# A change to a kernel

A Trainium2 kernel in raw Bass. Each change is traced through the code before it is run; then its result is given, and at the end why.

## The inputs

From the reference program:

~~~python
D_MODEL = 2048
BATCH = 1
SEQ = 256
DEPTH = 2
CHUNK = 64
HEAD_DIM = 64
ROPE_THETA = 10000.0
EPS = 1e-6
NEG_INF = -1e30
A_HEADS = 8
A_BACK = 8
REL_CLIP = 128
A_WIDTH = A_HEADS * HEAD_DIM
B_HEADS = 16
B_KV_HEADS = 2
B_GROUP = B_HEADS // B_KV_HEADS
WINDOW = 128
B_BACK = WINDOW // CHUNK - 1
B_WIDTH = B_HEADS * HEAD_DIM
B_KV_WIDTH = B_KV_HEADS * HEAD_DIM
C_HEADS = 4
C_DIM = HEAD_DIM
C_VDIM = 2 * HEAD_DIM
C_WIDTH = C_HEADS * C_VDIM
Q_BLOCK = 128
MIX_WIDTH = A_WIDTH + B_WIDTH + C_WIDTH
IN_COLS = [A_WIDTH, A_WIDTH, A_WIDTH, B_WIDTH, B_KV_WIDTH, B_KV_WIDTH, C_WIDTH, C_WIDTH, C_WIDTH]
IN_WIDTH = sum(IN_COLS)
D_FF = 4 * D_MODEL
kernel_name = "hybrid_chunk_streaming_encoder"
_drawn_inputs = setup_inputs
def setup_inputs(seed: int = 0) -> dict:
    key = jax.random.key(seed)
    ks = jax.random.split(key, 20)
    f32 = jnp.float32
    def nrm(k, shape, scale):
        return jax.random.normal(k, shape, f32) * scale
    def gain(k, shape):
        return 1.0 + 0.02 * jax.random.normal(k, shape, f32)
    L = DEPTH
    return {
        "x": jax.random.normal(ks[0], (BATCH, SEQ, D_MODEL), f32),
        "norm1_g": gain(ks[1], (L, D_MODEL)),
        "w_in": nrm(ks[2], (L, D_MODEL, IN_WIDTH), D_MODEL ** -0.5),
        "a_qnorm_g": gain(ks[3], (L, HEAD_DIM)),
        "a_knorm_g": gain(ks[4], (L, HEAD_DIM)),
        "a_rel_bias": nrm(ks[5], (L, A_HEADS, 2 * REL_CLIP + 1), 0.1),
        "b_qnorm_g": gain(ks[6], (L, HEAD_DIM)),
        "b_knorm_g": gain(ks[7], (L, HEAD_DIM)),
        "b_sinks": nrm(ks[8], (L, B_HEADS), 0.5),
        "c_qnorm_g": gain(ks[9], (L, C_DIM)),
        "c_knorm_g": gain(ks[10], (L, C_DIM)),
        "c_lambda_q1": nrm(ks[11], (L, C_DIM), 0.1),
        "c_lambda_k1": nrm(ks[12], (L, C_DIM), 0.1),
        "c_lambda_q2": nrm(ks[13], (L, C_DIM), 0.1),
        "c_lambda_k2": nrm(ks[14], (L, C_DIM), 0.1),
        "c_subln_g": gain(ks[15], (L, C_VDIM)),
        "w_out": nrm(ks[16], (L, MIX_WIDTH, D_MODEL), MIX_WIDTH ** -0.5),
        "norm2_g": gain(ks[17], (L, D_MODEL)),
        "w_up": nrm(ks[18], (L, D_MODEL, D_FF), D_MODEL ** -0.5),
        "w_down": nrm(ks[19], (L, D_FF, D_MODEL), D_FF ** -0.5),
    }
def setup_inputs(seed=0):
    import zlib
    import numpy as np
    out = dict(_drawn_inputs(seed))
    spreads = {}
    factors = {'norm1_g': 3.223,
     'a_qnorm_g': 8.0,
     'a_knorm_g': 8.0,
     'a_rel_bias': 6.883,
     'b_qnorm_g': 8.0,
     'b_knorm_g': 8.0,
     'b_sinks': 8.0,
     'c_qnorm_g': 5.85,
     'c_knorm_g': 5.398,
     'c_lambda_q1': 4.092,
     'c_lambda_q2': 3.028,
     'c_lambda_k2': 2.67,
     'c_subln_g': 6.217}
    for name, (base, spread) in spreads.items():
        noise = np.random.default_rng([zlib.crc32(name.encode()), seed]).standard_normal(out[name].shape)
        drawn = base * np.exp(spread * noise) if base else spread * noise
        out[name] = __import__('jax').numpy.asarray(drawn.astype(out[name].dtype))
    for name, factor in factors.items():
        out[name] = (out[name] * factor).astype(out[name].dtype)
    return out
~~~

## The kernel

This version passes the check below. Parts that the changes do not touch are left out, as marked.

~~~python
from contextlib import ExitStack
import concourse.bass as bass
import numpy as np
from concourse import mybir
F32 = mybir.dt.float32
F32R = mybir.dt.float32r
I32 = mybir.dt.int32
ALU = mybir.AluOpType
ACT = mybir.ActivationFunctionType
AX_X = mybir.AxisListType.X
P = 128
D = 2048
SEQ = 256
DEPTH = 2
CHUNK = 64
HD = 64
EPS = 1e-6
MASKED = -8e30
RT = SEQ // P
KT = D // P
IN_W = 4352
D_FF = 4 * D
CW = 512
REL = 128
RB = 2 * REL + 1
EXT = 384
PROJ = [("Cq", 2816, 512), ("Ck", 3328, 512), ("Cv", 3840, 512), ("Bkv", 2560, 256), ("Bq0", 1536, 512),
        ("Bq1", 2048, 512), ("Aq", 0, 512), ("Ak", 512, 512), ("Av", 1024, 512)]
NPROJ = len(PROJ)
UPC = 8
QK = [0, 1, 3, 4, 5, 6, 7]
ROPED = [0, 1, 3, 4, 5]
PU = NPROJ * UPC
PAIRS_CB, PAIRS_A = [6, 7, 2, 3, 4, 5], [0, 1]
OUT = ([(c, k) for c in (0, 1) for k in PAIRS_CB] + [(c, k) for k in PAIRS_A for c in (0, 1)]
       + [(c, k) for c in (2, 3) for k in PAIRS_CB + PAIRS_A])
OUT_LAST = {c: PU + max(i for i, u in enumerate(OUT) if u[0] == c) for c in range(4)}
UP0 = PU + len(OUT)
LOOP0 = UP0 + 32
LOOPS, LOOP_UNITS = 3, 64
DOWN3 = LOOP0 + LOOPS * LOOP_UNITS
UNITS = DOWN3 + 32
AHEAD = 4
RAWS = 8
FIRST_LOADS = 4
CHUNKS = NPROJ + 4 + 4 + 4 * LOOPS + 2
EVICTIONS = [(CHUNKS - 1) // 2, CHUNKS // 2]
LOOP_EVICTIONS = 2
PAIR_UNITS = 32
KPS = 8
# ... lines 51 to 66 stand in the diff
POOL_SCALES = {61: 6, 69: 7}
JOBS = 32
PAIRS = JOBS // 2
PAIR_AT = {**{25 + 4 * h: h for h in range(4)}, **{49 + 2 * n: 4 + n for n in range(8)}, **{71 + 2 * n: 12 + n for n in range(4)}}
EXPS = {s + 1: n for s, n in PAIR_AT.items()}
SCORES_AT = {s - (7 <= n <= 12 or n == 15): n for s, n in PAIR_AT.items()}
COMBINE = {s + 3: n for s, n in PAIR_AT.items() if n < 4}
WEIGHT = {s + (1 if n == 4 else 2): n for s, n in PAIR_AT.items() if n >= 4}
EXPS_FIRST = [s for s, n in EXPS.items() if n == 4]
FILLS = 28
PROBS_T = {**{s + 5: n for s, n in PAIR_AT.items() if n < 4},
           **{s + 3 + m: 2 * n - 4 + m for s, n in PAIR_AT.items() if n >= 4 for m in range(2)}}
VALUES = {s + (7 if n < 4 else 7 if n == 11 else 5): n for s, n in PAIR_AT.items()}
MIXES = len(VALUES)
POST_C = {46: 0, 50: 1}
T_USE = {**{n + 3: ("x1", 5 + n) for n in range(3)}, 14: ("qk", 0, 0), 15: ("qk", 0, 1), 23: ("qk", 1, 0), 24: ("qk", 1, 1),
         39: ("qk", 3, 0), 46: ("qk", 4, 0), 47: ("qk", 4, 1), 53: ("qk", 5, 0), 55: ("qk", 5, 1), 57: ("mixC", 6),
         59: ("qk", 6, 0), 61: ("qk", 6, 1), 65: ("mixC", 7), 67: ("qk", 7, 0), 69: ("qk", 7, 1)}
for _c in range(4):
    for _n in range(2):
        T_USE[OUT_LAST[_c] + 2 + 2 * _n + (3 if _c == 1 else 0)] = ("x2", 2 * _c + _n)
for _n in range(4):
    T_USE[DOWN3 + 22 + 2 * _n] = ("x1", _n)
T_USE[DOWN3 + 29] = ("x1", 4)
T_STEPS = sorted(T_USE)
T_NUMBER = {s: n for n, s in enumerate(T_STEPS)}
T_USES = len(T_STEPS)
T_BEFORE = 6
PANEL_STEPS = [s for s in T_STEPS if T_USE[s][0] != "qk"]
PANEL_NUMBER = {s: n for n, s in enumerate(PANEL_STEPS)}
PANELS = len(PANEL_STEPS)
PANELS_BEFORE = 5
PANEL_OF_MIX = {T_USE[s][1]: n for n, s in enumerate(PANEL_STEPS) if T_USE[s][0] == "mixC"}
FIRST_X2 = min(n for n, s in enumerate(PANEL_STEPS) if T_USE[s][0] == "x2")
NORM_AT = {11: (0, 1), 13: (0, 0), 20: (1, 1), 22: (1, 0), 38: (3, 0), 45: (4, 0), 46: (4, 1), 52: (5, 0), 54: (5, 1),
           58: (6, 0), 60: (6, 1), 66: (7, 0), 68: (7, 1)}
NORMS = list(NORM_AT.values())
ROPES = [(0, 0), (1, 0), (3, 0), (3, 1), (4, 0), (4, 1), (5, 0), (5, 1)]
STATS_AT = {8 * c + 7 + 1: c for c in QK}
STATS_EARLY = (56, 64)
EARLY_PANELS = [s for s in PANEL_STEPS if s < UPC]
FIRST_HI = {**{s: [s + 3] for s in range(6)}, 6: [9, 10], 7: [11]}
FIRST_SPLITS = {**{s: [s + 2] for s in range(6)}, 6: [8, 9], 7: [10, 11]}
EXPS_X1, EXPS_X2 = 0, {OUT_LAST[c] + 1: c for c in range(4)}
EXPS_X1_LATE = {DOWN3 + 22 + 2 * c: c for c in range(3)}
G1, G1_NEXT, G2, A_GAIN, SUBLN, NLAM, SINK, NSINK, ONE, PARS = 0, 16, 32, 48, 49, 50, 51, 67, 83, 84
R_G1, R_G2, R_AQ, R_AK, R_SUB, ROWS = 0, 32, 64, 66, 68, 70
C_ID, C_MASK, C_MASKB, C_COS, C_SIN, CONSTS = 0, 128, 384, 640, 704, 768
def sliding(j):
    return 8 <= j < 24
def width(j):
    return 2 * P if sliding(j) else 3 * P
CONST_COS = P
# ... lines 120 to 129 left out
def encoder(nc, x_in, norm1_g, w_in, a_qnorm_g, a_knorm_g, a_rel_bias, b_qnorm_g, b_knorm_g, b_sinks, c_qnorm_g,
            c_knorm_g, c_lambda_q1, c_lambda_k1, c_lambda_q2, c_lambda_k2, c_subln_g, w_out, norm2_g, w_up, w_down,
            consts, out):
    with ExitStack() as ctx:
# ... lines 134 to 174 left out
            s_raw = mlp_only.enter_context(nc.sbuf_tensor("s_raw", [P, 2, 4, P], F32))
        rope_c = sb("rope_c", [P, 4, RT, HD])
# ... lines 177 to 247 left out
        dve_chain, pool_chain = sem("dve_chain"), sem("pool_chain")
# ... lines 249 to 256 left out
        extra_raw, extra_cast, extra_done = sem("extra_raw"), sem("extra_cast"), sem("extra_done")
# ... lines 258 to 260 left out
        s_raw_ready, s_hi_ready, s_done = sem("s_raw_ready"), sem("s_hi_ready"), sem("s_done")
        diag_ready, scale_ready, scale_copied = sem("diag_ready"), sem("scale_ready"), sem("scale_copied")
        H_CHUNKS = 16
        class Place:
# ... lines 265 to 269 left out
            def unit(self, u):
                return self.at(UNITS, u, LOOP_UNITS)
# ... lines 272 to 280 left out
        def has_own_lo(pl, u):
            return pl.unit(u) % UNITS in SUMMED_PAIR
        def lo_of(pl, u):
            return lo_own[:, :, :] if has_own_lo(pl, u) else w_lo[:, u % AHEAD, :, :]
        def mlp_steps(first, kinds):
            s, n = first, {UP0: 13, LOOP0: 17, TAIL: 17 + 4 * LOOPS}[first]
            for kind in kinds:
                if kind in ("pair", "first"):
                    for d in range(2 if kind == "pair" else 1):
                        for m in range(2 * KPS):
                            yield s, "pair", None, d, m, None
# ... lines 292 to 304 left out
        def layer_steps(eng, l, do_mix, do_mlp):
# ... lines 306 to 310 left out
            for i in range(LOOPS):
                for st in mlp_steps(LOOP0, ["pair", "up"]):
                    do_mlp(Place(l, i), *st)
            for st in mlp_steps(LOOP0, ["first"]):
                do_mlp(Place(l, LOOPS), *st)
# ... lines 316 to 324 left out
        def late_chunk(s, part, c, k, lag):
            if part == "up":
                if k == lag and c > 0:
                    return c - 1, (c - 1) + (0 if s < LOOP0 else 4)
                return None
            if c == 0 and k == lag:
                return 3, 3 if s < DOWN3 else 3 + 4 * LOOPS
            return None
        def pair_at(pl, u):
            w = u - LOOP0 + LOOP_UNITS * (pl.i or 0)
            if 0 <= w < TAIL - LOOP0 and w % LOOP_UNITS < PAIR_UNITS:
                return w // LOOP_UNITS, w % PAIR_UNITS // (2 * KPS), w % (2 * KPS)
            return None
        def seven_at(pl, u):
            at = pair_at(pl, u)
            if at is None or at[2] // 2 not in SEVEN_AT[at[1]]:
                return None
            turn, d, m = at
            return m % 2, pl.l * SEVENS + turn * TURN_SEVENS + d * len(SEVEN_AT[0]) + SEVEN_AT[d].index(m // 2)
# ... lines 344 to 347 left out
        def sevens_after(pl, d):
            return pl.l * SEVENS + pl.i * TURN_SEVENS + sum(len(SEVEN_AT[e]) for e in range(d + 1))
        def k_blocks(kp):
            return 8 * (kp // 4) + kp % 4, 8 * (kp // 4) + kp % 4 + 4
        def sums_made(pl, s, part, c, k, lag):
            if part == "up" and c == 2 and k == lag:
                return 0, pl.l * 2 * TURNS + 2 * (0 if s < LOOP0 else pl.i + 1)
            if part == "pair" and c == 0 and k == lag:
                return 1, pl.l * 2 * TURNS + 2 * pl.i + 1
# ... lines 357 to 362 left out
        def used(pl, s):
            return pl.l < DEPTH - 1 or s < DOWN3
# ... lines 365 to 369 left out
        def _(sp):
# ... lines 371 to 409 left out
            def load_up(pl, u, c, k):
                i = 0 if pl.i is None else pl.i
                col = (c + (0 if u < LOOP0 else 4)) * CW + i * (4 * CW)
                load(pl, u, w_up, D_FF, pl.l * (D * D_FF) + k * 2 * P * D_FF + col, CW)
            def load_down(pl, u, c, k):
                row = LOOPS * D + k * 2 * P
                load(pl, u, w_down, D, pl.l * (D_FF * D) + row * D + c * CW, CW)
            def load_pair(pl, u, turn, d, m):
                raw_is_free(pl, u)
                row = turn * D + k_blocks(ORDER[d][m // 2])[m % 2] * P
                sp.dma_start(raw_ring[:, u % RAWS, :, :].rearrange("p j n -> p (j n)"),
                             bass.AP(w_down.tensor, pl.l * (D_FF * D) + row * D + d * 2 * CW, [[D, P], [1, 2 * CW]])).then_inc(raw_loaded[u % RAWS], 16)
            def mlp(pl, s, part, buf, c, k, n):
# ... lines 423 to 425 left out
                elif part == "pair" and pl.i == LOOPS:
                    load_down(pl, u, 2, u - LOOP0 - 2 * KPS)
                elif part == "pair":
                    load_up(pl, u, 0, u - LOOP0 - PAIR_UNITS)
                elif part == "up":
# ... lines 431 to 461 left out
        def _(pe):
# ... lines 463 to 489 left out
            def up_unit(pl, u, k, chunk):
                slot, p, bank = u % AHEAD, chunk % 2, up_banks(chunk)
                if k == 0:
                    pe.wait_ge(evicted[p], pl.evictions(chunk))
                if k == 0 and pl.i is not None and chunk == 18:
                    pe.wait_ge(pair_out, pl.l * LOOPS + pl.i + 1)
                pe.wait_ge(hi_ready, pl.unit(u + 1))
                tiles = [(2 * k + j, f, slot, j) for j in range(2) for f in range(4)]
                for kt, f, w, j in tiles:
                    both = xt_both[:, kt, :, :].rearrange("p h q -> p (h q)")
                    if kt == 0 and pl.i is not None and chunk == 17:
                        pe.wait_ge(x_back, moves(pl, 1) + f + 1)
                    pe.matmul(bank[:, f, :], w_hi[:, w, j, f * P:(f + 1) * P], both, start=kt == 0, stop=False, skip_group_check=True)
                unit_is_split(pl, u)
                for kt, f, w, j in tiles:
                    mm = pe.matmul(bank[:, f, 0:SEQ], w_lo[:, w, j, f * P:(f + 1) * P], xt[0][:, kt, :], start=False,
                                   stop=kt == KT - 1, skip_group_check=True)
                mm.then_inc(unit_done, 1)
            def three(bank, a, w, first, hold=None):
                (a_hi, a_lo), (b_hi, b_lo) = a, w
                pe.matmul(bank, a_hi, b_hi, start=first, stop=False, skip_group_check=True)
                pe.matmul(bank, a_lo, b_hi, start=False, stop=False, skip_group_check=True)
                if hold is not None:
                    hold()
                return pe.matmul(bank, a_hi, b_lo, start=False, stop=True, skip_group_check=True)
            def h_tile(kt, r):
                return [t[:, kt, r * P:(r + 1) * P] for t in ht]
            def w_tile(u, h):
                return [t[:, u % AHEAD, h, :] for t in (w_hi, w_lo)]
            def quarter(r, h):
                return psum[:, {(1, 1): 4, (0, 0): 5, (0, 1): 6, (1, 0): 7}[r, h], :]
            QUARTERS = [(1, 1), (0, 0), (0, 1), (1, 0)]
            def pair_steps(pl, s, d, m):
                kp, half = ORDER[d][m // 2], m % 2
                a, b = k_blocks(kp)
                if d == 0 and m in (0, KPS):
                    pe.wait_ge(h_done, pl.at(H_CHUNKS, 2 + 2 * (m // KPS), 4))
                if m // 2 in SEVEN_AT[d]:
                    if not half:
                        seven_products(pl, s, d, kp, a, b)
                else:
                    pe.wait_ge(hi_ready, pl.unit(s + 1))
                    kt = b if half else a
                    for n, (r, h) in enumerate(QUARTERS):
                        if m == 0:
                            pe.wait_ge(x_banked, moves(pl, d) + n + 1)
                        for t in h_tile(kt, r):
                            pe.matmul(quarter(r, h), t, w_hi[:, s % AHEAD, h, :], start=False, stop=False, skip_group_check=True)
                    unit_is_split(pl, s)
                    for r, h in QUARTERS:
                        mm = pe.matmul(quarter(r, h), h_tile(kt, r)[0], lo_of(pl, s)[:, h, :], start=False, stop=True, skip_group_check=True)
                    mm.then_inc(unit_done, 1)
            def seven_products(pl, s, d, kp, a, b):
                first, last = kp == SEVEN[0], kp == KPS - 1
                _, number = seven_at(pl, s)
# ... lines 545 to 551 stand in the diff
                def s_tile(n):
                    if kp == EXTRA:
                        return [t[:, n, :] for t in (extra_hi, extra_lo)]
                    return [t[:, SEVEN.index(kp), n, :] for t in (s_hi, s_lo)]
                def own():
                    if first and d == 1:
                        pe.wait_ge(totals_out, pl.l * TURNS + pl.i + 1)
                    pe.wait_ge(hi_ready, pl.unit(s + 1))
                    three(psum[:, 0, :], h_tile(a, 0), w_tile(s, 0), first, lambda: unit_is_split(pl, s))
                    three(psum[:, 1, :], s_tile(0), w_tile(s, 1), first).then_inc(unit_done, 2 if swap else 1)
                def quarters():
                    pe.wait_ge(hi_ready, pl.unit(s + 2))
                    mm = three(quarter(0, 0), h_tile(b, 0), w_tile(s + 1, 0), False, lambda: unit_is_split(pl, s + 1))
                    if last:
                        mm.then_inc(pair_done, 1)
                    mm = three(quarter(0, 1), s_tile(3), w_tile(s + 1, 1), False)
                    if last:
                        mm.then_inc(pair_done, 1)
                    elif not swap:
                        mm.then_inc(unit_done, 1)
                if swap:
                    quarters()
                    own()
                else:
                    own()
                    quarters()
                products = [(quarter(1, 0), h_tile(b, 1), 2, False), (psum[:, 2, :], s_tile(1), 1, first), (psum[:, 3, :], s_tile(2), 0, first)]
                pe.wait_ge(t_hi_ready, number + 1)
                if last:
                    bank, of, t, _ = products.pop(0)
                    mm = three(bank, of, [t_hi[:, t, :], t_lo[:, t, :]], False, lambda: pe.wait_ge(t_lo_ready, number + 1))
                    mm.then_inc(pair_done, 1)
                for bank, (a_hi, a_lo), t, start in products:
                    pe.matmul(bank, a_hi, t_hi[:, t, :], start=start, stop=False, skip_group_check=True)
                    pe.matmul(bank, a_lo, t_hi[:, t, :], start=False, stop=False, skip_group_check=True)
                pe.wait_ge(t_lo_ready, number + 1)
                for bank, (a_hi, a_lo), t, start in products:
                    mm = pe.matmul(bank, a_hi, t_lo[:, t, :], start=False, stop=True, skip_group_check=True)
                mm.then_inc(sevens_done, 1)
            def warm(n):
                for _ in range(n):
                    pe.transpose(ps_rows[:, 0:P], ident, ident)
            def transposes(blocks, bank=ps_t):
                for n, b in enumerate(blocks):
                    mm = pe.transpose(bank[:, n * P:(n + 1) * P], b, ident)
                mm.then_inc(t_ready, 1)
            def x_panel(k):
                return [x[:, r, kt * P:(kt + 1) * P] for kt in (2 * k, 2 * k + 1) for r in range(RT)]
            def use_t(pl, s):
                use = T_USE[s]
                if use[0] == "qk":
                    c = use[1]
                    pe.wait_ge(normed, pl.at(len(NORMS), NORMS.index(use[1:]) + 1))
# ... lines 605 to 720 left out
            def mlp(pl, s, part, buf, c, k, n):
                if part == "up":
                    if s < LOOP0 and c == 0:
# ... lines 724 to 737 left out
                elif part == "pair":
                    pair_steps(pl, s, c, k)
                else:
                    if k == 0 and c == 2:
                        pe.wait_ge(x_back, (pl.l + 1) * BANK_MOVES - 2)
                    if k == 0 and c == 3:
                        pe.wait_ge(totals_out, (pl.l + 1) * TURNS)
# ... lines 745 to 766 left out
        def _(act):
            def split_hi(pl, u, cols=CW):
                act.wait_ge(raw_loaded[u % RAWS], pl.at(16 * UNITS // RAWS, 16 * (u // RAWS + 1), 16 * LOOP_UNITS // RAWS))
# ... lines 770 to 785 left out
            def negate_ahead(pl, u):
                act.wait_ge(raw_loaded[u % RAWS], pl.at(16 * UNITS // RAWS, 16 * (u // RAWS + 1), 16 * LOOP_UNITS // RAWS))
                layer, v = divmod(pl.unit(u), UNITS)
                n = SUMMED_PAIR.index(v)
                if n or layer:
                    act.wait_ge(unit_done, (layer if n else layer - 1) * UNITS + SUMMED_PAIR[n - 1] + 1 + AHEAD)
                act.activation(lo_own[:, :, :], raw_ring[:, u % RAWS, :, :], ACT.Copy, scale=-1.0).then_inc(lo_negated, 1)
            QUARTERS = [(1, 1), (0, 0), (0, 1), (1, 0)]
            def x_to_bank(pl, turn, d, n):
                first = pl.l * BANK_MOVES + 8 * turn + 4 * d
                if d:
                    act.wait_ge(x_back, first - 4 + n + 1)
                    if turn:
                        act.wait_ge(pair_out, pl.l * LOOPS + turn)
# ... lines 800 to 803 left out
            def bank_to_x(pl, s, d, n):
                if n == 0:
                    act.wait_ge(unit_done, pl.unit(s + 1 + AHEAD))
                else:
                    act.wait_ge(pair_done, pl.at(LOOPS * 6 + 3, 3 * d + n, 6))
# ... lines 809 to 878 left out
                    act.copy(ht[0][:, n % 12, :], ps_v[:, 0:SEQ]).then_inc(pair_hi, 1)
            def mix(pl, s):
                u = s + AHEAD
                if pl.l == 0 and s == 18:
                    tables()
                if s - 1 in PANEL_NUMBER and s - 1 not in EARLY_PANELS:
                    hi_of_panel(pl, s - 1)
                if s in EARLY_PANELS:
                    hi_of_panel(pl, s)
                if pl.l == 0 and s < 3:
                    hi_of_panel(pl, None, 2 + s)
                if s in EXPS_FIRST:
                    for m in range(2):
                        exponentials(pl, 2 * EXPS[s] + m)
                if pl.l == 0 and s in FIRST_HI:
                    for v in FIRST_HI[s]:
                        split_hi(pl, v)
                else:
                    split_hi(pl, u, PROJ[u // UPC][2] if u < PU else CW)
                if pl.l == 0 and s < 4:
                    square_x(pl, 0, s, 2 * s if s else None, [(x_loaded[2 * s], 16), (x_loaded[2 * s + 1], 16)])
                if pl.l and s == EXPS_X1:
                    square_x(pl, 0, 3, pl.at(16, 6), [(evicted[0], pl.at(EVICTIONS[0], 1))])
                if s in EXPS_X2:
                    c = EXPS_X2[s]
                    square_x(pl, 1, c, pl.at(16, 8 + 2 * c), [(evicted[(NPROJ + c) % 2], pl.evictions(NPROJ + c) + 1)])
                evicts = s < PU and s % UPC == UPC - 1
                if evicts:
                    if s in VALUES:
                        copy_values(pl, VALUES[s])
                    if s in T_USE and T_USE[s][0] == "qk":
                        copy_qk(pl, s)
                    evict_proj(pl, s // UPC)
                if s in VALUES and not evicts:
                    copy_values(pl, VALUES[s])
                if s in T_USE and T_USE[s][0] == "qk" and not evicts:
                    copy_qk(pl, s)
                if s in EXPS and s not in EXPS_FIRST:
                    for m in range(2):
                        exponentials(pl, 2 * EXPS[s] + m)
            def activations(pl, s, part, c, k, n):
                if part == "up" and k == UPC - 1:
                    act.wait_ge(unit_done, pl.unit(s + 1 + AHEAD))
                    act.copy(mlp_t[c % 2][:, :].rearrange("p (f q) -> p f q", f=4), up_banks(n)[:, :, SEQ:2 * SEQ]).then_inc(lo_out, 1)
                late = late_chunk(s, part, c, k, 1)
                if late is not None:
                    q, count = late
                    act.wait_ge(relu2, pl.at(H_CHUNKS, count + 1, 4))
                    act.activation(ht[0][:, 4 * q:4 * q + 4, :].rearrange("p k n -> p (k n)"), mlp_t[q % 2][:, :], ACT.Square)
                    act.activation(mlp_t[q % 2][:, :], mlp_t[q % 2][:, :], ACT.Square).then_inc(h_hi, 1)
                made = sums_made(pl, s, part, c, k, 3)
                if made is not None:
                    b, count = made
# ... lines 932 to 939 stand in the diff
                    hi_of_panel(pl, s - 1)
                if has_own_lo(pl, s + NEGATED_AHEAD):
                    negate_ahead(pl, s + NEGATED_AHEAD)
                if pl.l < DEPTH - 1 or s + AHEAD < UNITS:
                    split_hi(pl, s + AHEAD)
                if part == "pair" and k == 2 * KPS - 3:
                    for b in range(4):
                        bank_to_x(pl, s, c, b)
                        if c == 0 and pl.i < LOOPS:
                            x_to_bank(pl, pl.i, 1, b)
                if part == "up" and c == 3 and 2 <= k < 6:
                    if k == 2:
                        act.wait_ge(evicted[1], pl.evictions(n - 1) + 1)
                    x_to_bank(pl, 0 if s < LOOP0 else pl.i + 1, 0, k - 2)
                activations(pl, s, part, c, k, n)
                if s in EXPS_X2:
                    cc = EXPS_X2[s]
                    square_x(pl, 1, cc, pl.at(16, 8 + 2 * cc), [(evicted[(NPROJ + cc) % 2], pl.evictions(NPROJ + cc) + 1)])
                if s in EXPS_X1_LATE and used(pl, s):
                    cc = EXPS_X1_LATE[s]
                    m = CHUNKS - 4 + cc
                    square_x(pl, 0, cc, pl.at(16, 16 + 2 * cc), [(x_summed, pl.l + 1) if cc < 2 else (evicted[m % 2], pl.evictions(m) + 1)])
            def tables():
                act.wait_ge(ext_ready, 1)
                act.dma_start(ext_dram.rearrange("l h n -> (l h) n"), rel_rows[:, 0:EXT]).then_inc(ext_stored, 16)
                act.wait_ge(lam_dot, 1)
                act.activation(lam[:, :], lam[:, :], ACT.Exp).then_inc(lam_exp, 1)
            act.dma_start(const[:, 0:P], consts[:, C_ID:C_ID + P]).then_inc(ident_loaded, 16)
            act.sem_inc(pv_copied, 1)
            start = Place(0)
            for n in range(2):
                hi_of_panel(start, None, n)
                split_hi(start, n)
            split_hi(start, 2)
            for l in range(DEPTH):
                layer_steps(act, l, mix, mlp)
        @block.vector
        def _(dve):
            links = [0]
            def link(ins):
                links[0] += 1
                ins.then_inc(dve_chain, 1)
                dve.wait_ge(dve_chain, links[0])
            def split_lo(pl, u, cols=CW):
                if follows_seven(pl, u - 2) and seven_at(pl, u - 2)[0] == 1:
                    t_lo_of(seven_at(pl, u - 2)[1])
                after, seven = seven_at(pl, u + 1), seven_at(pl, u)
                if after is not None and after[0] == 0 and seven is None:
                    first_sums(pl, u + 1)
                if seven is not None and seven[0] == 0:
                    dve.wait_ge(t2_ready, seven[1] + 1)
                    dve.tensor_tensor(t_raw[:, 2, :], raw_ring[:, (u + 1) % RAWS, 0, :], t_raw[:, 1, :], ALU.subtract).then_inc(t_raw_ready, 1)
                dve.wait_ge(hi_ready, pl.unit(u + 1))
                dve.tensor_tensor(w_lo[:, u % AHEAD, :, 0:cols], raw_ring[:, u % RAWS, :, 0:cols],
                                  w_hi[:, u % AHEAD, :, 0:cols].bitcast(F32), ALU.subtract).then_inc(split_done, 1)
                if seven is not None and seven[0] == 1:
                    if pair_at(pl, u)[1:] == (1, 2 * SEVEN_AT[1][0] + 1):
# ... lines 997 to 1008 left out
            def first_sums(pl, u):
                for v in (u, u + 1):
                    dve.wait_ge(raw_loaded[v % RAWS], pl.at(16 * UNITS // RAWS, 16 * (v // RAWS + 1), 16 * LOOP_UNITS // RAWS))
# ... lines 1012 to 1028 left out
            def token_lo(b, count):
                _, where, nb = s_places(b)
                dve.wait_ge(s_hi_ready, count + 1)
                dve.tensor_tensor(s_lo[:, where, :, :], s_raw[:, 0:nb, :, :], s_hi[:, where, :, :].bitcast(F32), ALU.subtract).then_inc(s_done, 1)
            def quarter_x(r, h, d):
                return x[:, r, (2 * d + h) * CW:(2 * d + h + 1) * CW]
            def take_totals(pl, turn):
                dve.wait_ge(sevens_done, pl.l * SEVENS + turn * TURN_SEVENS + len(SEVEN_AT[0]))
# ... lines 1037 to 1045 left out
            def add_totals(pl, n):
                if n == 0:
                    dve.wait_ge(x_back, (pl.l + 1) * BANK_MOVES)
                    dve.wait_ge(totals_out, (pl.l + 1) * TURNS)
# ... lines 1050 to 1180 left out
            def post_c(pl, part):
                if part == 0:
# ... lines 1183 to 1284 left out
            def mlp(pl, s, part, buf, c, k, n):
# ... lines 1286 to 1291 left out
                    row_norm(pl, 1)
                if s == UP0 + 3:
                    row_scales(pl)
                if s == UP0 + 6:
                    dve.wait_ge(scale_ready, pl.l + 1)
                    dve.tensor_copy(row_scale[:, :], psum[:, 0, 0:SEQ]).then_inc(scale_copied, 1)
                    dve.wait_ge(scale_copied, pl.l + 1)
                if part == "up" and pl.i is not None and c == 0 and k < 5:
                    add_second(pl, k)
                if s == TAIL:
                    dve.wait_ge(sevens_done, (pl.l + 1) * SEVENS)
                    dve.tensor_tensor(totals[:, :, :], psum[:, 0:4, :], totals[:, :, :], ALU.add).then_inc(totals_out, 1)
                if TAIL < s < TAIL + 5:
                    for n_sum in range(2):
                        add_totals(pl, 2 * (s - TAIL - 1) + n_sum)
                if part == "down" and k == UPC - 1:
                    p = n % 2
                    final = pl.l == DEPTH - 1 and s == UNITS - 1
                    if not final:
                        dve.wait_ge(unit_done, pl.unit(s + 1 + AHEAD))
                    dve.wait_ge(evicted[p], pl.evictions(n))
                    for r in range(RT):
                        v = x[:, r, (c % 4) * CW:(c % 4 + 1) * CW]
                        if final and r == 0:
                            dve.wait_ge(row0_done, 1)
                        if final and r == 1:
                            last.then_inc(row0_out, 1)
                            dve.wait_ge(unit_done, pl.unit(s + 1 + AHEAD))
                        last = dve.tensor_tensor(v, acc[:, 2 * p + r, :], v, ALU.add)
                    last.then_inc(evicted[p], 1)
                if s == UNITS - 1 and more:
                    split_lo(pl, s + AHEAD)
                if part == "up" and k == UPC - 1:
                    v = mlp_t[c % 2][:, :].rearrange("p (f q) -> p f q", f=4)
                    dve.wait_ge(lo_out, pl.at(H_CHUNKS, (c + 1) + (0 if s < LOOP0 else 4), 4))
                    dve.tensor_tensor(v, up_banks(n)[:, :, 0:SEQ], v, ALU.add).then_inc(evicted[n % 2], 1)
                late = late_chunk(s, part, c, k, 0)
                if late is not None:
                    q, count = late
                    m = 16 if part == "pair" else n - 1
                    dve.wait_ge(evicted[m % 2], pl.evictions(m) + 1)
                    v = mlp_t[q % 2][:, :].rearrange("p (f q) -> p f q", f=4)
                    dve.scalar_tensor_tensor(v, v, 0.0, row_scale[:, :].unsqueeze(1).to_broadcast([P, 4, SEQ]), ALU.max, ALU.mult).then_inc(relu2, 1)
                made = sums_made(pl, s, part, c, k, 4)
                if made is not None:
                    token_lo(*made)
                late = late_chunk(s, part, c, k, 2)
                if late is not None:
                    q, count = late
                    dve.wait_ge(h_hi, pl.at(H_CHUNKS, count + 1, 4))
                    v = slice(4 * q, 4 * q + 4)
                    dve.tensor_tensor(ht[1][:, v, :].rearrange("p k n -> p (k n)"), mlp_t[q % 2][:, :],
                                      ht[0][:, v, :].bitcast(F32).rearrange("p k n -> p (k n)"), ALU.subtract).then_inc(h_done, 1)
# ... lines 1345 to 1354 stand in the diff
            def tables():
                dve.wait_ge(rel_loaded, 16)
                link(dve.tensor_scalar(rel_rows[:, 0:RB], rel_rows[:, 0:RB], 8.0, None, ALU.mult))
                dve.tensor_copy(rel_rows[:, RB:EXT], bcast(rel_rows[:, RB - 1:RB], [DEPTH * 8, EXT - RB])).then_inc(ext_ready, 1)
                dve.wait_ge(lam_loaded, 16 * 4)
                for l in range(DEPTH):
                    for m in range(2):
                        a, b = (lam_in[:, n * P + l * HD:n * P + (l + 1) * HD] for n in (2 * m, 2 * m + 1))
                        last = dve.tensor_tensor_reduce(mixed[:, 1, (2 * l + m) * HD:(2 * l + m + 1) * HD], a, b, 1.0, 0.0,
                                                        ALU.mult, ALU.add, lam[:, 2 * l + m:2 * l + m + 1])
                last.then_inc(lam_dot, 1)
            def parameters():
                dve.wait_ge(rows_t, 1)
                def both(first, n):
                    return ps_rows[:, first:first + DEPTH * n].rearrange("p (l k) -> p l k", l=DEPTH)
                dve.tensor_copy(par[:, :, G2:G2 + KT], both(R_G2, KT))
                link(dve.tensor_copy(par[:, :, A_GAIN:A_GAIN + 1], both(R_AQ, 1)))
                dve.tensor_tensor(par[:, :, A_GAIN:A_GAIN + 1], both(R_AK, 1), par[:, :, A_GAIN:A_GAIN + 1], ALU.mult)
                for l in range(DEPTH):
                    nxt = min(l + 1, DEPTH - 1)
                    dve.tensor_copy(par[:, l, G1_NEXT:G1_NEXT + KT], ps_rows[:, R_G1 + nxt * KT:R_G1 + (nxt + 1) * KT])
                    dve.tensor_scalar(par[:, l, SUBLN:SUBLN + 1], ps_rows[:, R_SUB + l:R_SUB + l + 1], 1.0 - lam_init(l), None, ALU.mult)
                dve.wait_ge(misc_loaded, 16)
                link(dve.tensor_scalar(par[:, :, NSINK:NSINK + 16], par[:, :, SINK:SINK + 16], -1.0, None, ALU.mult))
                dve.wait_ge(const_loaded, 16)
                dve.wait_ge(lam_exp, 1)
                for l in range(DEPTH):
                    link(dve.scalar_tensor_tensor(par[:, l, NLAM:NLAM + 1], lam[:, 2 * l + 1:2 * l + 2], -lam_init(l),
                                                  lam[:, 2 * l:2 * l + 1], ALU.add, ALU.subtract))
            dve.sem_inc(split_done, RAWS)
            dve.memset(panel[:, 0, 0, 0:P], 0.0).then_inc(zeroed, 1)
            dve.memset(bias_t[0:CHUNK, :, 0:CHUNK], MASKED)
            dve.memset(par[:, :, ONE:ONE + 1], 1.0)
            dve.wait_ge(t_ready, 1)
            dve.tensor_copy(par[:, :, G1:G1 + KT], psum[:, 6, 0:DEPTH * KT].rearrange("p (l k) -> p l k", l=DEPTH)).then_inc(t_free, 1)
            dve.wait_ge(t_free, 1)
            start = Place(0)
            panel_v(start, None, 0)
            panel_lo(start, None, 0)
            dve.sem_inc(maxed, 1)
            dve.sem_inc(pt_copied, 1)
            panel_v(start, None, 1)
            split_lo(start, 0)
            panel_lo(start, None, 1)
            split_lo(start, 1)
            for l in range(DEPTH):
                layer_steps(dve, l, mix, mlp)
        @block.gpsimd
        def _(pool):
            links = [0]
            def link(ins):
                links[0] += 1
                ins.then_inc(pool_chain, 1)
# ... lines 1408 to 1412 left out
            def load_small():
                pool.dma_start(rel_rows[:, 0:RB], a_rel_bias.rearrange("l h n -> (l h) n")).then_inc(rel_loaded, 16)
                for n, g in enumerate((c_lambda_q1, c_lambda_k1, c_lambda_q2, c_lambda_k2)):
                    pool.dma_start(lam_in[:, n * P:(n + 1) * P], bass.AP(g.tensor, 0, [[0, P], [1, P]])).then_inc(lam_loaded, 16)
                for g, row in ((a_qnorm_g, R_AQ), (a_knorm_g, R_AK)):
                    pool.dma_start(rows[row:row + DEPTH, :].rearrange("l (t d) -> l t d", t=2),
                                   bass.AP(g.tensor, 0, [[HD, DEPTH], [0, 2], [1, HD]])).then_inc(rows_loaded, 16)
                pool.dma_start(rows[R_SUB:R_SUB + DEPTH, :], c_subln_g).then_inc(rows_loaded, 16)
                pool.dma_start(rows[R_G2:R_G2 + DEPTH * KT, :], norm2_g.rearrange("l (k p) -> (l k) p", p=P)).then_inc(rows_loaded, 16)
                pool.dma_start(par[:, :, SINK:SINK + 16],
                               bass.AP(b_sinks.tensor, 0, [[0, P], [16, DEPTH], [1, 16]])).then_inc(misc_loaded, 16)
            def rope_tables(l):
                half = HD // 2
                cos, sin = (const[:, k:k + RT * half].rearrange("p (r d) -> p r d", r=RT) for k in (CONST_COS, CONST_SIN))
                for t in range(4):
                    for lo in (0, half):
                        own = gains[:, l, t, lo:lo + half].unsqueeze(1).to_broadcast([P, RT, half])
                        other = gains[:, l, t, half - lo:HD - lo].unsqueeze(1).to_broadcast([P, RT, half])
                        pool.tensor_tensor(rope_c[:, t, :, lo:lo + half], cos, own, ALU.mult)
                        last = pool.tensor_tensor(rope_s[:, t, :, lo:lo + half], sin, other, ALU.mult)
                link(last)
                pool.sem_inc(rope_ready, 1)
            def rsqrt(dst, sq, n, scale, row=0):
                v = small[:, row, 0:n]
                link(pool.tensor_scalar(v, sq, scale, EPS, ALU.mult, ALU.add))
                return pool.tensor_tensor(dst, v, minus_half[:, 0:n], ALU.pow)
            def head_scale(l, c):
                n = 4 if c == 3 else 16
                pool.wait_ge(summed, Place(l).at(len(QK), QK.index(c) + 1))
                rsqrt(small[:, 8, 0:n], small[:, 5, 0:n], n, 1.0 / HD).then_inc(head_rstd, 1)
            def chunk(l, c):
                heads = 2 if c == 3 else 8
                n = RT * heads * HD
                pl = Place(l)
                v = head_in[:, 0:n]
                t = {0: 0, 1: 1, 3: 2, 4: 3, 5: 3}[c]
                half = HD // 2
                a = v.rearrange("p (r h d) -> p r h d", r=RT, h=heads)
                b = head_sq[:, 0:n].rearrange("p (r h d) -> p r h d", r=RT, h=heads)
                def table(rope, r, lo, m):
                    return rope[:, t, r, lo:lo + m].unsqueeze(1).to_broadcast([P, heads, m])
                for r in range(1 if c < 2 else RT):
                    lo, hi = slice(0, half), slice(half, HD)
                    a_r, b_r = a[:, r], b[:, r]
                    pool.tensor_tensor(b_r[:, :, lo], a_r[:, :, hi], table(rope_s, r, 0, half), ALU.mult)
                    link(pool.tensor_tensor(b_r[:, :, hi], a_r[:, :, lo], table(rope_s, r, half, half), ALU.mult))
                    link(pool.tensor_tensor(a_r, a_r, table(rope_c, r, 0, HD), ALU.mult))
                    pool.tensor_tensor(a_r[:, :, lo], a_r[:, :, lo], b_r[:, :, lo], ALU.subtract)
                    pool.tensor_tensor(a_r[:, :, hi], a_r[:, :, hi], b_r[:, :, hi], ALU.add).then_inc(roped, 1)
            pool.memset(minus_half[:, :], -0.5)
            pool.wait_ge(x_loaded[3], 16)
            load_rotation()
            pool.wait_ge(cos_loaded, 16)
# ... lines 1466 to 1472 stand in the diff
                rsqrt(rstd[:, 0, :], small[:, 4, 0:RT], RT, 1.0 / D).then_inc(rstd_ready, 1)
                if l == 0:
                    load_small()
                for c in ROPED:
                    if c == 5:
                        pool.wait_ge(c_summed, pl.l + 1)
                        rsqrt(small[:, 7, 0:8], small[:, 6, 0:8], 8, 1.0 / P, 2).then_inc(c_rstd, 1)
                    head_scale(l, c)
                    chunk(l, c)
                for n, u in enumerate(SUMMED_UNITS):
                    if u == SUMMED_PAIR[0]:
                        pool.wait_ge(row_total2, pl.l + 1)
                        rsqrt(rstd[:, 1, :], small[:, 4, 0:RT], RT, 1.0 / D).then_inc(rstd_ready, 1)
                    if u in POOL_SCALES:
                        head_scale(l, POOL_SCALES[u])
                    pool.wait_ge(lo_negated, pl.at(len(SUMMED_UNITS), n + 1))
                    pool.dma_start(lo_of(pl, u), raw_ring[:, u % RAWS, :, :],
                                   accum_op=ALU.add).then_inc(lo_sum_of(pl, u)[0], 16)
_INS = ["x", "norm1_g", "w_in", "a_qnorm_g", "a_knorm_g", "a_rel_bias", "b_qnorm_g", "b_knorm_g", "b_sinks", "c_qnorm_g",
        "c_knorm_g", "c_lambda_q1", "c_lambda_k1", "c_lambda_q2", "c_lambda_k2", "c_subln_g", "w_out", "norm2_g", "w_up",
        "w_down"]
def _constants():
    c = np.zeros((P, CONSTS), np.float32)
    c[:, C_ID:C_ID + P] = np.eye(P, dtype=np.float32)
    row = np.arange(P)[:, None] // CHUNK + 2
    col = np.arange(SEQ)[None, :] // CHUNK
    c[:, C_MASK:C_MASK + SEQ] = np.where(col <= row, 0.0, MASKED)
    c[:, C_MASKB:C_MASKB + SEQ] = np.where((col <= row) & (col >= row - 1), 0.0, MASKED)
    inv = (np.float32(1.0) / (np.float32(10000.0) ** (np.arange(0, HD, 2, dtype=np.float32) / np.float32(HD)))).astype(np.float32)
    ang = np.arange(SEQ, dtype=np.float32)[:, None] * inv[None, :]
    half = HD // 2
    for r in range(RT):
        c[:, C_COS + r * half:C_COS + (r + 1) * half] = np.cos(ang[r * P:(r + 1) * P])
        c[:, C_SIN + r * half:C_SIN + (r + 1) * half] = np.sin(ang[r * P:(r + 1) * P])
    return c
def kernel(**inputs):
    import concourse.bacc as _bacc
    from concourse.bass_utils import run_bass_kernel_spmd as _run
    nc = _bacc.Bacc("TRN2", target_bir_lowering=False, num_devices=1)
    arrays, args = {}, []
    for name in _INS + ["consts"]:
        a = np.ascontiguousarray(_constants() if name == "consts" else inputs[name])
        arrays[f"in_{name}_dram"] = a
        args.append(nc.dram_tensor(f"in_{name}_dram", a.shape, mybir.dt.from_np(a.dtype), kind="ExternalInput").ap())
    args.append(nc.dram_tensor("out_0_dram", (1, SEQ, D), F32, kind="ExternalOutput").ap())
    encoder(nc, *args)
    r = _run(nc, [arrays], core_ids=[0])
    return r.results[0]["out_0_dram"]
~~~

## The check

Each version is built for the chip and then run in the instruction-level simulator with its race detector on. The run must end, and the outputs must be finite and agree with the reference within bounds. A version can fail by a data race, a semaphore race, a deadlock, NaN or inf, wrong values, a read of memory that it has not written, or a refusal by the build. The simulator fills memory that was never written with NaN and refuses most reads of bytes that still belong to an earlier tile. The race detector takes semaphore waits and drains, with what follows from them, as order. Queue order serves between TensorE's matmuls and transposes, except in the row-tile case below; on another engine it does not order a compute instruction's write after an earlier compute instruction's read, whatever the distance. It also counts as data races, when nothing orders them, two engines on one PSUM bank and 32-partition quadrant, reads included; two matmuls from different row tiles of one tiling mode into one bank and quadrant; and two Pool instructions in which different Q7 cores both read or both write the same 16 partitions, the cores being counted from each operand's start partition. A wait on an engine's compute instruction covers its earlier compute instructions. Most reads of SBUF or PSUM bytes last written under another tensor's name are refused, padding included.

## Change 1, to the kernel above

~~~diff
--- before.py
+++ after.py
@@ -51,16 +51,16 @@
 SEVEN = (1, 3, 5, 7)
 BLOCKS = {b: [kp % 4 for kp in SEVEN if kp // 4 == b] for b in range(2)}
 EXTRA = 6
-ORDER = [tuple(range(KPS)), (0, 1, 3, 2, 5, EXTRA, 4, 7)]
-SEVEN_AT = [(1, 3, 5, 7), (1, 2, 4, 5, 7)]
+ORDER = [(0, 1, 3, 2, 5, EXTRA, 4, 7)] * 2
+SEVEN_AT = [(1, 2, 4, 5, 7)] * 2
 TURN_SEVENS = sum(len(at) for at in SEVEN_AT)
 SEVENS = LOOPS * TURN_SEVENS + len(SEVEN_AT[0])
 BANK_MOVES = (2 * LOOPS + 1) * 4
 TAIL = DOWN3 + 2 * KPS
 TURNS = LOOPS + 1
 SUMMED_UNITS = list(range(55, 83, 2))
-SUMMED_PAIR = [LOOP0 + LOOP_UNITS * i + m for i in range(LOOPS) for m in (0, 8, 16, 28)]
-SUMMED_PAIR += [DOWN3, DOWN3 + 8]
+SUMMED_PAIR = [LOOP0 + LOOP_UNITS * i + m for i in range(LOOPS) for m in (0, 12, 16, 28)]
+SUMMED_PAIR += [DOWN3, DOWN3 + 12]
 SUMMED_UNITS += SUMMED_PAIR
 NEGATED_AHEAD = 6
 VECTOR_SPLITS = UNITS - len(SUMMED_UNITS)
@@ -545,7 +545,7 @@
                 if d == 0:
                     pe.wait_ge(s_done, pl.l * 2 * TURNS + 2 * pl.i + kp // 4 + 1)
                 if kp == EXTRA:
-                    pe.wait_ge(extra_done, pl.l * LOOPS + pl.i + 1)
+                    pe.wait_ge(extra_done, pl.l * TURNS + pl.i + 1)
                 if first and d == 0:
                     pe.wait_ge(evicted[0], pl.evictions(18))
                 swap = last or first and d == 1
@@ -932,8 +932,8 @@
                     act.wait_ge(s_raw_ready, count + 1)
                     _, where, nb = s_places(b)
                     act.copy(s_hi[:, where, :, :], s_raw[:, 0:nb, :, :]).then_inc(s_hi_ready, 1)
-                if part == "pair" and c == 0 and k == 6 and pl.i < LOOPS:
-                    act.wait_ge(extra_raw, pl.l * LOOPS + pl.i + 1)
+                if part == "pair" and c == 0 and k == 6:
+                    act.wait_ge(extra_raw, pl.l * TURNS + pl.i + 1)
                     act.copy(extra_hi[:, :, :], s_raw[:, 0, :, :]).then_inc(extra_cast, 1)
             def mlp(pl, s, part, buf, c, k, n):
                 if s - 1 in PANEL_NUMBER and used(pl, s - 1):
@@ -1345,10 +1345,10 @@
                 made = sums_made(pl, s, part, c, k, 2)
                 if made is not None:
                     token_sums(made[0])
-                if part == "pair" and c == 0 and k == 5 and pl.i < LOOPS:
+                if part == "pair" and c == 0 and k == 5:
                     sums_of(slice(EXTRA % 4, EXTRA % 4 + 1), 1, extra_raw)
-                if part == "pair" and c == 0 and k == 7 and pl.i < LOOPS:
-                    dve.wait_ge(extra_cast, pl.l * LOOPS + pl.i + 1)
+                if part == "pair" and c == 0 and k == 7:
+                    dve.wait_ge(extra_cast, pl.l * TURNS + pl.i + 1)
                     dve.tensor_tensor(extra_lo[:, :, :], s_raw[:, 0, :, :], extra_hi[:, :, :].bitcast(F32), ALU.subtract).then_inc(extra_done, 1)
                 if s in PANEL_NUMBER and used(pl, s):
                     panel_v(pl, s)
@@ -1466,7 +1466,7 @@
             pool.wait_ge(gains_loaded, 16 * 4)
             for l in range(DEPTH):
                 if l:
-                    pool.wait_ge(s_done, l * 2 * TURNS)
+                    pool.wait_ge(extra_done, l * TURNS)
                 rope_tables(l)
                 pl = Place(l)
                 pool.wait_ge(row_total, pl.l + 1)
~~~

### Trace

Step 1. The hunks in order.
- Hunk 1: `ORDER` and `SEVEN_AT` for d=0 take d=1's values. `TURN_SEVENS` goes 9 to 10 and `SEVENS` 31 to 35. `SUMMED_PAIR` moves its second member from m=8 to m=12, and the tail's from DOWN3+8 to DOWN3+12 (`lo_own`, `lo_negated`).
- Hunk 2: PE waits `extra_done` at `pl.l * TURNS + pl.i + 1`.
- Hunk 3: ACT's `extra_hi` cast also runs in the tail, i=3.
- Hunk 4: DVE's `extra_raw` sums and `extra_lo` also run in the tail.
- Hunk 5: Pool waits `extra_done >= l * TURNS` before `rope_tables`.

Step 2. Which units are sevens? Positions 1,2,4,5,7 of (0,1,3,2,5,6,4,7) give kp 1,3,5,6,7. Plain are kp 0,2,4 at m=0-1, 6-7 and 12-13. Summed units must be plain, because seven units read `w_tile` with `w_lo`. m=0, m=12, 16 (d=1, m=0) and 28 (d=1, m=12) are all plain. Old m=8 would now be kp=5, a seven, so that move is required.

Step 3. Are the h blocks ready in the new d=0 order? PE waits `h_done` for 2 chunks at m=0 and 4 at m=8. Positions 0..3 hold kp 0,1,3,2, with blocks 0..7 from chunks 0 and 1. Positions 4..7 hold kp 5,6,4,7, blocks 8..15. The wait at m=8 stands before the branch on `SEVEN_AT`, so it also runs when m=8 opens a seven. `load_pair` indexes the same `ORDER[d]`, so weights and tokens match.

Step 4. The s tiles. kp=3 moves to units 4-5 and needs `s_done` 2i+1, made during the up phase. kp=5 moves to unit 8 and needs 2i+2, made at k=2 (DVE), 3 (ACT), 4 (DVE). None of those steps needs unit 8. kp=6 at unit 10 needs `extra_done` i+1: DVE k=5, ACT k=6, DVE k=7. DVE step 7 precedes any dependence on unit 10 among the printed lines.

Step 5. Counts of the extra semaphores. Each layer now makes i=0,1,2,3, four increments of `extra_raw`, `extra_cast` and `extra_done`, and TURNS=4. Layer 0 tail waits 4; layer 1 i=0 waits 5; layer 1 tail waits 8. In d=1 PE waits the same value, already met. The three counts agree.

Step 6. Sevens numbering. Layer 0, turn 0: d=0 numbers 0..4, d=1 5..9. Turn 2 ends at 29. The tail has `turn = w // 64 = 3`, numbers 30..34. Layer 1 starts at 35 = SEVENS. `take_totals` waits l*35 + turn*10 + 5, which is all of d=0. `s == TAIL` waits 35(l+1). `pair_done` still gets three per d, since kp=7 remains last and swapped. `first` is still kp=1, so `start=first` opens psum banks 0..3 before kp=3 or kp=5 adds to them.

Step 7. Does tail use of `s_raw` race? At k=5 DVE rewrites `s_raw[:, 0]` after `token_lo` read it at k=4; that is queue order only on DVE unless something waits. `sums_of` stands in lines left out, so its wait cannot be quoted. Its call is independent of i, and the preceding `s_done` increment is available to it. ACT's read of `s_raw` at k=3 is covered by `s_hi_ready`. `extra_lo` waits `extra_cast`, so it follows the ACT read and the k=5 write.

Step 8. `extra_hi` rewritten in the tail at ACT k=6, while PE read it last in turn 2, d=1, units 26-27? Units of the following up phase were split after `unit_done` waits far past these, and PE completes in order. Ordered. `extra_lo` on DVE follows through `extra_cast`.

Step 9. Memory reuse with `rope_c`. `s_raw` is 2*4*128*4 = 4096 bytes per partition and comes from `mlp_only`, so `rope_c` can lie over it. The last access of `s_raw` in layer 0 is now the tail's `extra_lo`, whose own increment is the fourth `extra_done`. Pool waits 4 before `rope_tables(1)`. That wait also covers ACT's cast and the earlier `token_lo`. The old `s_done` wait would have fallen short; the new one reaches far enough.

Step 10. Can Pool wait there for ever? DVE at DOWN3+7 needs only ACT's step DOWN3+6. Before that wait Pool finishes the DMA for DOWN3+12, whose negation ACT issues at DOWN3+6, before the cast in the same step. No circle.

Step 11. `lo_own` is a single buffer. Gaps were 8, 8, 12; they are now 12, 4, 12. For m=16 ACT negates at s=10, waiting `unit_done` for unit 12, which is ahead of ACT's own step. PE's unit 12 needs `hi_ready` through unit 12, issued at ACT s=8. It needs the Pool sum, whose negation came at s=6 after unit 0. So far it can proceed.

Step 12. Unit 12 also follows the seven at units 10-11, which needs `t_hi_ready` and `t_lo_ready`. DVE calls `t_lo_of` at the latest in `split_lo(13)`, DVE step 9, before that call waits `hi_ready` 14, which ACT gives at s=9. ACT's making of `t_hi` is in lines left out. If it happens in `split_hi(13)` or earlier, the negation at s=10 is safe; if in `split_hi(14)`, ACT would block itself. One bound exists: at k=13 ACT, having done `split_hi(17)`, waits `pair_done` for units 14-15, so there `t_hi` is made no later than two units past the seven's second. The same lag for 10-11 gives `split_hi(13)`, s=9. The DVE lag of two has the same form.

Step 13. Other inputs of step 10. `negate_ahead(16)` needs raw slot 0 loaded again, so unit 8 must be released: its hi split is at ACT s=4 and its lo split at DVE step 4, with seven sums near there. Unit 12's slot 4 needs unit 4 released, whose lo split is at DVE step 0. Both are early. The `split_done` arithmetic is in lines left out; the summed count is unchanged.

Step 14. Back-to-back sevens at units 2-3 and 4-5 in d=0. The deferred `t_lo_of` for units 4-5 falls in `split_lo(7)`, DVE step 3, after step 2's sums, so ACT's k=3 work is not starved. PE at units 2-3 waits `evicted[0]` for chunk 16, evicted in the up phase. Nothing circular.

Step 15. Weighing. Counts, block order and the reuse of `s_raw` close on printed lines, and kp=6 by seven products is algebra that d=1 already used. The riskiest new access is the overwrite of `lo_own` for m=16 at ACT step 10; it is ordered by the wait on `SUMMED_PAIR[n - 1] + 1 + AHEAD`, and a deadlock there depends only on the unseen place of `t_hi`, which the bound in step 12 makes unlikely. The forecast is a pass, with deadlock the leading alternative.

Verdict before the run: it passes the check (chance of passing: 80 in 100).

### Result

The version passed the check. It also gave the right result on a Trainium2 chip.

## Why change 1 passed

A near version failed with a data race:

~~~text
RaceCondition: Single-core race (core 0)
WRITE(s_raw) without proper synchronization with prior op WRITE(rope_c) which is Pool instruction #126, but this WRITE is only synchronized with Pool instructions through #111.
Prior Instruction I-21658 :  PL TensorTensor wait:S[s_done]>=8 out=[dt.float32@rope_c_set:[[512, 128], [64, 2], [1, 32]]] in=[dt.float32@const_set+128:[[264, 128], [1, 64]], dt.float32@gains_set+256:[[512, 128], [0, 2], [1, 32]]] op=AluOpType.mult 
[cut]
~~~

From that version to this one:

~~~diff
--- before.py
+++ after.py
@@ -1467,5 +1467,5 @@
             for l in range(DEPTH):
                 if l:
-                    pool.wait_ge(s_done, l * 2 * TURNS)
+                    pool.wait_ge(extra_done, l * TURNS)
                 rope_tables(l)
                 pl = Place(l)
~~~

The easiest place to break is the reuse of memory between layers. `s_raw` is allocated through `mlp_only`, and `rope_c`, which Pool writes for layer 1, shares its bytes, as the race report between the two names shows. The change drops `pl.i < LOOPS`, so the layer 0 tail now rewrites `s_raw` at k=5 through `sums_of(..., extra_raw)` and reads it at k=6 (ACT) and k=7 (DVE).

`s_done` reaches 8 (`l * 2 * TURNS` with l=1) at the tail's k=4 `token_lo`, before those accesses. The near version kept that wait. Its message shows a Pool TensorTensor with `S[s_done]>=8` writing `rope_c`, then an unordered write of `s_raw`, likely the k=5 sums. The printed part of the message, which is cut, gives neither the instruction that writes `s_raw` nor its step.

The version that passed waits `pool.wait_ge(extra_done, l * TURNS)`, which is 4. The fourth increment rides on the tail's `extra_lo` subtraction, the last printed access of `s_raw` in layer 0. That instruction waits `extra_cast`, so ACT's read is covered too. In the kernel before the change the tail made no extra sums, so 8 on `s_done` was enough. The deciding rule is the check's: semaphore waits count as order.

The trace in hindsight. The forecast was right. Step 9 decided it: it found that `s_raw` and `rope_c` can share bytes, that the old `s_done` wait falls short, and that 4 on `extra_done` is enough.

Step 10 is false twice. "Pool finishes the DMA": Pool only issues `dma_start` after `lo_negated`, and no printed wait of Pool up to the one on `extra_done` covers its completion. "needs only ACT's step DOWN3+6": by step 12's mapping, DVE step DOWN3+7 runs `split_lo` for DOWN3+11, which waits for the hi split at ACT step DOWN3+7. That still makes no circle, since ACT's hi split at step DOWN3+7 waits only for its load and for PE's unit DOWN3+7, a plain one ahead of the units that need `extra_done`.

Steps 7, 12 and 13 rested partly on left-out lines. The pass settles their doubts for the simulator: no race on the k=5 rewrite and no deadlock over `t_hi`.

To carry over. When a change adds a later use of a buffer whose bytes another tensor takes over, check that the new owner's wait counts the last added access and not an earlier milestone: here `extra_done` at 4, where `s_done` at 8 came too soon.
